# A change to a kernel

A Trainium2 kernel in Tile. Each change is traced through the code before it is run; then its result is given, and at the end why.

## The inputs

From the reference program:

~~~python
D_MODEL = 1024
BATCH = 1
SEQ = 256
DEPTH = 2
HEAD_DIM = 64
DIL_GROUPS = ((128, 1), (512, 4), (2048, 16))
DIL_HEADS_PER_GROUP = 4
DIL_HEADS = DIL_HEADS_PER_GROUP * len(DIL_GROUPS)
DIL_WIDTH = DIL_HEADS * HEAD_DIM
DIL_OUT = DIL_HEADS_PER_GROUP * HEAD_DIM
HYENA_WIDTH = 512
HYENA_ORDER = 2
HYENA_BANDS = 16
HYENA_EMB = 2 * HYENA_BANDS + 1
HYENA_HIDDEN = 64
HYENA_DECAY_MIN = -math.log(1e-2) / 1.5
HYENA_DECAY_MAX = -math.log(1e-2) / 0.3
SHORT_CONV = 3
HY_IN = (HYENA_ORDER + 1) * HYENA_WIDTH
SWA_Q_HEADS = 8
SWA_KV_HEADS = 2
SWA_RADIUS = 128
SWA_BLOCK = 128
SWA_WIDTH = SWA_Q_HEADS * HEAD_DIM
SWA_IN = (SWA_Q_HEADS + 2 * SWA_KV_HEADS) * HEAD_DIM
N_BRANCHES = 3
GATE_IN = N_BRANCHES * D_MODEL
IN_SPLITS = (3 * DIL_WIDTH, 3 * DIL_WIDTH + HY_IN, 3 * DIL_WIDTH + HY_IN + SWA_IN)
IN_WIDTH = 3 * DIL_WIDTH + HY_IN + SWA_IN + GATE_IN
ROPE_THETA = 10000.0
PEER_HEADS = 8
PEER_KEYS = 128
PEER_EXPERTS = PEER_KEYS * PEER_KEYS
PEER_QUERY = 256
~~~

The reference program's inputs, by name, type and shape:

~~~text
x: float32 [1, 256, 1024]
c: float32 [1, 1024]
w_ada: float32 [2, 1024, 6144]
b_ada: float32 [2, 6144]
w_in: float32 [2, 1024, 7680]
conv_w: float32 [2, 3, 1536]
conv_b: float32 [2, 1536]
hy_w1: float32 [2, 33, 64]
hy_b1: float32 [2, 64]
hy_w2: float32 [2, 64, 64]
hy_b2: float32 [2, 64]
hy_w3: float32 [2, 64, 2048]
hy_freq: float32 [2, 2, 64]
hy_log_decay: float32 [2, 2048]
hy_bias: float32 [2, 2, 512]
attn_sink: float32 [2, 8]
w_branch_a: float32 [2, 256, 1024]
w_branch_b: float32 [2, 512, 1024]
w_branch_c: float32 [2, 512, 1024]
w_out: float32 [2, 1024, 1024]
ln_g: float32 [2, 2, 1024]
ln_b: float32 [2, 2, 1024]
peer_wq: float32 [2, 1024, 2048]
peer_keys: float32 [2, 8, 2, 128, 128]
peer_u: float32 [2, 16384, 1024]
peer_v: float32 [2, 16384, 1024]
~~~

## The kernel

This version passes the check below. Parts that the changes do not touch are left out, as marked.

~~~python
import math
from contextlib import ExitStack
import numpy as np
import concourse.bass as bass
from concourse import mybir
F32 = mybir.dt.float32
F32R = mybir.dt.float32r
BF16 = mybir.dt.bfloat16
F16 = mybir.dt.float16
U32 = mybir.dt.uint32
AF = mybir.ActivationFunctionType
ALU = mybir.AluOpType
AX = mybir.AxisListType
PSUM = bass.MemoryType.PSUM
DEPTH = 2
ALPHA = (2 * DEPTH) ** 0.25
# ... lines 17 to 26 stand in the diff
def two_pi_parts():
    c1 = 6.28125
    c2 = float(np.float32(np.round((TWO_PI - c1) * 2.0 ** 21) / 2.0 ** 21))
    c3 = float(np.float32(TWO_PI - c1 - c2))
    return c1, c2, c3
class Stream:
    def __init__(self, nc, raw_pool, part_pool, bufs, ahead):
        self.nc, self.raw_pool, self.part_pool = nc, raw_pool, part_pool
        self.bufs, self.ahead = bufs, ahead
# ... lines 36 to 38 left out
    def add(self, key, ap, split="v"):
        self.items.append((key, ap, split))
    def _load(self):
        while self.n_load < len(self.items):
            i = self.n_load
            j = i - self.bufs
# ... lines 45 to 67 left out
        for _ in range(n):
            if self.n_split < min(self.pos + self.bufs, len(self.items)):
                self._split()
    def get(self, key, ahead=None):
        i = self.pos
        assert self.items[i][0] == key, (self.items[i][0], key)
        self.raw.pop(i - 1, None)
        self.parts.pop(i - 1, None)
        while self.n_split <= min(i + (self.ahead if ahead is None else ahead), len(self.items) - 1):
            if not self._split():
                assert self.n_split > i
                break
        self._load()
        self.pos += 1
        return self.parts[i] if self.items[i][2] else self.raw[i]
class Background:
    def __init__(self):
        self.queue = []
    def add(self, gen):
        self.queue.append(gen)
    def pump(self, n=1):
        for _ in range(n):
            while self.queue:
                try:
                    next(self.queue[0])
                    break
                except StopIteration:
                    self.queue.pop(0)
            if not self.queue:
                return
    def drain(self):
        while self.queue:
            self.pump()
class Trunk:
    def __init__(self, tc, ctx, a, out):
        self.tc, self.ctx, self.a, self.out = tc, ctx, a, out
        nc = self.nc = tc.nc
        self.const = ctx.enter_context(tc.tile_pool(name="const", bufs=1))
        self.keep = ctx.enter_context(tc.tile_pool(name="keep", bufs=1))
        self.rawp = ctx.enter_context(tc.tile_pool(name="rawp", bufs=3))
        self.hip = ctx.enter_context(tc.tile_pool(name="hip", bufs=3))
        self.wk = ctx.enter_context(tc.tile_pool(name="wk", bufs=6))
        self.sm = ctx.enter_context(tc.tile_pool(name="sm", bufs=2))
        self.pj = ctx.enter_context(tc.tile_pool(name="pj", bufs=2, space=PSUM))
        self.bgp = ctx.enter_context(tc.tile_pool(name="bgp", bufs=3, space=PSUM))
        self.op = ctx.enter_context(tc.tile_pool(name="op", bufs=1, space=PSUM))
# ... lines 114 to 126 stand in the diff
        wl = wl.rearrange("p (k n) -> p k n", k=nk)
        for kk in range(nk):
            if kk and mid:
                mid()
            k = k0 + kk
            for T in Ts:
                s = slice(T * 128, T * 128 + 128)
# ... lines 134 to 136 left out
    def feat_mm(self, ps, xh, xl, hl, mid=None):
        wh, wl = hl
        wh = wh.rearrange("p (k n) -> p k n", k=8)
        wl = wl.rearrange("p (k n) -> p k n", k=8)
        for k in range(8):
            if k == 4 and mid:
                mid()
            for j, (m, x) in enumerate(((wh, xh), (wh, xl), (wl, xh))):
                self.nc.tensor.matmul(ps, m[:, k, :], x[:, k, :],
                                      start=(k == 0 and j == 0), stop=(k == 7 and j == 2))
    def rsqrt(self, out, v, eps, tmp):
        nc = self.nc
        nc.vector.tensor_scalar(out=tmp, in0=v, scalar1=eps, scalar2=None, op0=ALU.add)
        nc.scalar.activation(out=tmp, in_=tmp, func=AF.Ln)
        nc.scalar.activation(out=out, in_=tmp, func=AF.Exp, scale=-0.5)
        nc.vector.scalar_tensor_tensor(out=tmp, in0=v, scalar=eps, in1=out, op0=ALU.add, op1=ALU.mult)
        nc.vector.tensor_tensor(out=tmp, in0=tmp, in1=out, op=ALU.mult)
        nc.vector.tensor_scalar(out=tmp, in0=tmp, scalar1=-0.5, scalar2=1.5, op0=ALU.mult, op1=ALU.add)
        nc.vector.tensor_tensor(out=out, in0=out, in1=tmp, op=ALU.mult)
    def setup(self):
        nc, a = self.nc, self.a
        c = self.const
        self.left = ExitStack()
        self.su = self.left.enter_context(self.tc.tile_pool(name="su", bufs=SU))
        self.ada_todo = [(l, j, k, h) for l in range(DEPTH) for j in range(6) for k in range(8) for h in range(2)]
        self.ada_tiles = {}
        self.ada_pos = self.ada_next = 0
        self.ada_done = None
# ... lines 165 to 189 stand in the diff
        self.ul = self.keep.tile([128, 8, 256], F32R, name="ul")
        self.adac = c.tile([128, DEPTH, 6, 8], F32, name="adac")
        self.gbc = None
    def new_x(self):
        self.xctx = ExitStack()
        self.xp = self.xctx.enter_context(self.tc.tile_pool(name="xp", bufs=1, side="right"))
        self.x = self.xp.tile([128, 2, 1024], F32, name="x")
    def plan(self):
        a, st = self.a, self.st
        n2 = (128 - N1 - NG) // 2
        for l in range(DEPTH):
            def tok(*ns):
                for n in ns:
                    for kp in range(4):
                        st.add(("tok", l, n, kp), a["wtok"][l, n, kp], "vg"[kp % 2])
            tok(0, 1, 2, 3, 4, 5)
            for n in range(12):
                st.add(("hyd", l, n), a["whyd"][l, n], "vg"[n % 2])
            tok(6, 7, 10, 11, 8, 9)
            for b in (0, 2, 1):
                for h in range(2):
                    for i in self.br_tiles(b, h):
                        st.add(("br", l, i), a["wbr"][l, i])
# ... lines 213 to 234 left out
    def ada_load(self):
        head = 32
        end = min(self.ada_pos + SU, head) if self.ada_pos < head - 1 else min(self.ada_pos + 2, len(self.ada_todo))
        while self.ada_next < end:
            i = self.ada_next
            l, j, k, h = self.ada_todo[i]
            if i < head:
                t = self.su.tile([128, 512], F32, tag="su", name="su")
            else:
                t = self.sm.tile([128, 512], F32, tag="adaw", name="adaw")
            self.ada_tiles[i] = t
            self.nc.sync.dma_start(out=t, in_=self.a["wada"][l, j, k, h])
            self.ada_next += 1
    def ada(self, until, most=1000):
        nc = self.nc
        while most:
# ... lines 251 to 254 left out
            if self.ada_pos == len(self.ada_todo) or self.ada_todo[self.ada_pos][:2] > until:
                return
            l, j, k, h = self.ada_todo[self.ada_pos]
            self.ada_load()
            w = self.ada_tiles.pop(self.ada_pos)
            self.ada_pos += 1
            most -= 1
            if k == 0 and h == 0:
                self.acc = self.sm.tile([128, 1024], F32, tag="acc", name="acc", bufs=1)
            acc = self.acc[:, h * 512:h * 512 + 512]
            if k == 0:
                nc.vector.tensor_scalar(out=acc, in0=w, scalar1=self.cond[:, 0:1], scalar2=None, op0=ALU.mult)
            else:
                nc.vector.scalar_tensor_tensor(out=acc, in0=w, scalar=self.cond[:, k:k + 1], in1=acc,
                                               op0=ALU.mult, op1=ALU.add)
            if (k, h) == (7, 1):
                self.ada_done = l, j
    def ada_column(self):
# ... lines 273 to 283 stand in the diff
        nc = self.nc
        self.gbc = self.xp.tile([128, 1024], F32, tag="gbc", name="gbc")
        for h in range(2):
            p = self.bp()
            for m in range(4):
                nc.tensor.matmul(p[:, m * 128:m * 128 + 128],
                                 self.adac[:, l, j, h * 4 + m:h * 4 + m + 1].to_broadcast([128, 128]), self.ident,
                                 start=True, stop=True)
            nc.scalar.activation(out=self.gbc[:, h * 512:h * 512 + 512], in_=p, func=AF.Copy)
    def u_columns(self, sc, sh, ln):
        nc = self.nc
        if ln is not None:
            g, b = ln
            a2 = self.sm.tile([128, 8], F32, tag="a2", name="a2")
            b2 = self.sm.tile([128, 8], F32, tag="b2", name="b2")
            nc.gpsimd.tensor_tensor(out=a2, in0=g, in1=sc, op=ALU.mult)
            nc.gpsimd.tensor_tensor(out=b2, in0=b, in1=sc, op=ALU.mult)
            nc.gpsimd.tensor_tensor(out=b2, in0=b2, in1=sh, op=ALU.add)
            sc, sh = a2, b2
        self.ucol = sc, sh
    def u_part(self, T, k, eng=None):
        nc = self.nc
        sc, sh = self.ucol
        ts = slice(T * 128, T * 128 + 128)
        p = self.bp((128, 2, 128))
        t = self.wk.tile([128, 2, 128], F32, tag="wk", name="uft")
        for i in range(2):
            nc.tensor.transpose(p[:, i, :], self.x[:, T, (k + i) * 128:(k + i) * 128 + 128], self.ident)
        for i in range(2):
            a, b = sc[:, k + i:k + i + 1], sh[:, k + i:k + i + 1]
            nc.scalar.activation(out=t[:, i, :] if eng else self.uh[:, k + i, ts], in_=p[:, i, :],
                                 func=AF.Identity, scale=a, bias=b)
# ... lines 316 to 318 left out
        if eng:
            nc.scalar.activation(out=self.uh[:, k:k + 2, ts], in_=t, func=AF.Copy)
        (eng or nc.vector).tensor_tensor(out=self.ul[:, k:k + 2, ts], in0=t,
                                         in1=self.uh[:, k:k + 2, ts].bitcast(F32), op=ALU.subtract)
    def norm_part(self, T, h, acc):
        nc = self.nc
        if h == 0:
            self.stats[T] = self.sm.tile([128, 2, 6], F32, tag="stats", name="stats")
        sl = slice(h * 512, h * 512 + 512)
        t = self.wk.tile([128, 512], F32, tag="wk", name="nt")
        nc.vector.tensor_tensor(out=t, in0=acc, in1=self.gbc[:, sl], op=ALU.mult)
        nc.vector.scalar_tensor_tensor(out=self.x[:, T, sl], in0=self.x[:, T, sl], scalar=ALPHA, in1=t,
                                       op0=ALU.mult, op1=ALU.add)
        nc.vector.bn_stats(out=self.stats[T][:, h, :], in_=self.x[:, T, sl])
    def norm_stats(self, T):
        nc = self.nc
# ... lines 335 to 342 stand in the diff
                                     op0=ALU.subtract, op1=ALU.mult)
    def ln_cols(self, l, s):
        g = self.sm.tile([128, 2, 8], F32, tag="lnc", name="lnc")
        self.load(g, self.a["lncol"][l, s])
        return g[:, 0, :], g[:, 1, :]
    def scale_x(self, l, s):
        nc = self.nc
# ... lines 350 to 355 stand in the diff
                nc.gpsimd.tensor_tensor(out=self.x[:, T, :], in0=self.x[:, T, :], in1=w, op=op)
                yield
    def filters(self, l):
        nc, a = self.nc, self.a
        fwd, F = self.fwd, self.F
        c1, c2, c3 = two_pi_parts()
        with self.tc.tile_pool(name="fil", bufs=1, side="right") as fp:
            zt = fp.tile([33, 256], F32, name="zt")
            self.load(zt, a["zt"])
            w1 = fp.tile([33, 64], F32, name="w1")
# ... lines 366 to 381 stand in the diff
                nc.tensor.matmul(p, wcur, hcur, start=True, stop=True)
                yield
                ar = fp.tile([64, 256], F32, tag="ar", name="ar")
                rd = fp.tile([64, 256], F32, tag="rd", name="rd")
# ... lines 386 to 388 left out
                nc.vector.tensor_scalar(out=rd, in0=rd, scalar1=MAGIC, scalar2=None, op0=ALU.subtract)
                for cc in (c1, c2, c3):
                    nc.vector.scalar_tensor_tensor(out=ar, in0=rd, scalar=-cc, in1=ar, op0=ALU.mult, op1=ALU.add)
                nc.vector.tensor_scalar(out=ar, in0=ar, scalar1=PI_IN, scalar2=-PI_IN, op0=ALU.min, op1=ALU.max)
                h = fp.tile([64, 256], F32, name=f"h{i}")
# ... lines 394 to 401 stand in the diff
                for n in range(4):
                    d, o = divmod(n, 2)
                    p = self.bp()
                    nc.tensor.matmul(p, hcur[:, T * 128:T * 128 + 128], w3[:, n * 512:n * 512 + 512],
                                     start=True, stop=True)
                    dec = hh[:, T, d, o, :]
                    nc.scalar.activation(out=dec, in_=ld[:, n * 512:n * 512 + 512], func=AF.Exp, scale=nt[:, T:T + 1])
# ... lines 409 to 411 left out
                    yield
            nc.vector.tensor_tensor(out=todo[1], in0=todo[0], in1=todo[1], op=ALU.mult)
            nc.vector.memset(hh[0:1, 0, 1, :, :], 0.0)
            yield
# ... lines 416 to 443 stand in the diff
                    for T in range(2):
                        nc.tensor.matmul(p, fwd[:, T, m * 128:m * 128 + 128],
                                         su[:, T, o, :] if m < 2 else hh[:, T, 1, o, :], start=(T == 0), stop=(T == 1))
                    nc.vector.tensor_tensor(out=F[:, o, m, :], in0=p, in1=nb[:, o, :], op=ALU.mult)
                    yield
                p = self.bp((1, 512))
                for T in range(2):
                    nc.tensor.matmul(p, fwd[:, T, 256:257], su[:, T, o, :], start=(T == 0), stop=(T == 1))
                nc.vector.memset(F[0:1, o, 2, :], 0.0)
                nc.scalar.activation(out=F[:, o, 4, :], in_=F[:, o, 0, :], func=AF.Copy)
                nc.vector.tensor_tensor(out=F[0:1, o, 4, :], in0=p, in1=nb[0:1, o, :], op=ALU.mult)
                yield
    def rope(self, ps, T, w):
        nc = self.nc
        n = w // 64
        src = ps[:, 0:w].rearrange("p (h s d) -> p h s d", s=2, d=32)
        cos = self.rcos[:, T, :].unsqueeze(1).to_broadcast([128, n, 32])
        sin = self.rsin[:, T, :].unsqueeze(1).to_broadcast([128, n, 32])
        t1 = self.rpp.tile([128, 512], F32, tag="r1", name="r1")[:, 0:w]
        t2 = self.wk.tile([128, w], F32, tag="wk", name="r2")
        a1 = t1.rearrange("p (h s d) -> p h s d", s=2, d=32)
        a2 = t2.rearrange("p (h s d) -> p h s d", s=2, d=32)
        cos2 = self.rcos[:, T, :].unsqueeze(1).unsqueeze(1).to_broadcast([128, n, 2, 32])
# ... lines 467 to 472 left out
    def rope_chunk(self, n, ps):
# ... lines 474 to 476 left out
        for T in range(2):
# ... lines 478 to 484 left out
        for T, r in enumerate(rs):
# ... lines 486 to 489 left out
            i0 = 0
            while i0 < w // 128:
# ... lines 492 to 505 left out
                i0 = i1
            yield
    def attention(self, l):
# ... lines 509 to 513 left out
        def scores(u):
# ... lines 515 to 541 left out
            else:
# ... lines 543 to 550 left out
                for i in range(4):
                    nc.scalar.activation(out=s[:, i, :], in_=s[:, i, :], func=AF.Exp, scale=0.125,
                                         bias=neg[:, i:i + 1], accum_out=den[:, i:i + 1])
# ... lines 554 to 601 left out
        def store():
            y, hi, lo, b, nb, qt = state.pop("out")
# ... lines 604 to 624 left out
            t = self.wk.tile([128, 256], F32, tag="wk", name="hy")
# ... lines 626 to 640 left out
    def hyena(self, l):
        nc = self.nc
        z, F, fwd, inv, Y = self.z, self.F, self.fwd, self.inv, self.Y
        for o in range(2):
# ... lines 645 to 651 left out
                t = self.wk.tile([128, 512], F32, tag="wk", name="c1")
                t2 = self.wk.tile([128, 512], F32, tag="wk", name="c2")
# ... lines 654 to 669 left out
            else:
                for c0 in range(0, 4, 2):
                    zt = self.wk.tile([128, 2, 256], F32, tag="wk", name="zt1")
# ... lines 673 to 677 left out
                    for c in range(2):
                        nc.scalar.activation(out=zt[:, c, :], in_=p[:, c, :], func=AF.Copy,
                                             scale=self.hb1[:, c0 + c:c0 + c + 1])
# ... lines 681 to 686 left out
                    nc.vector.tensor_tensor(out=zt, in0=zt, in1=self.p2T[:, c0:c0 + 2, :], op=ALU.mult)
                    nc.scalar.activation(out=self.ybh[:, c0:c0 + 2, :], in_=zt, func=AF.Copy)
                    nc.vector.tensor_tensor(out=self.ybl[:, c0:c0 + 2, :], in0=zt,
                                            in1=self.ybh[:, c0:c0 + 2, :].bitcast(F32), op=ALU.subtract)
                    yield
    def open_layer(self, l):
        nc, a = self.nc, self.a
        self.right = ExitStack()
        self.hyp = hp = self.right.enter_context(self.tc.tile_pool(name="hyp", bufs=1, side="right"))
        self.F = hp.tile([128, 2, 5, 512], F32, name="F")
        self.fwd = hp.tile([128, 2, 512], F32, name="fwd")
        self.inv = hp.tile([128, 4, 256], F32, name="inv")
        self.conv = hp.tile([128, 12, 4], F32, name="conv")
        self.hb0 = hp.tile([128, 512], F32, name="hb0")
        self.hb1 = hp.tile([128, 4], F32, name="hb1")
        self.sink = hp.tile([128, 8], F32, name="sink")
        self.rcos = hp.tile([128, 2, 32], F32, name="rcos")
        self.rsin = hp.tile([128, 2, 32], F32, name="rsin")
        gen = self.filters(l)
        next(gen)
# ... lines 707 to 712 stand in the diff
        self.load(self.conv, a["conv"][l])
        self.load(self.inv, a["inv"])
        self.load(self.hb0, a["hy_bias"][l, 0].partition_broadcast(128))
        self.load(self.hb1, a["hb1"][l])
        self.load(self.sink, a["attn_sink"][l].partition_broadcast(128))
    def first_chunk(self, l):
# ... lines 719 to 723 left out
        self.st.run()
        self.u_part(0, 0, nc.gpsimd)
        if l:
            self.norm_part(1, 0, self.vacc[1][0])
        self.st.run()
        self.u_part(0, 2, nc.gpsimd)
        tiles = [self.st.get(("tok", l, 0, kp), 2 - kp) for kp in range(3)]
        ps = self.pair()
        mm = lambda T, kp: self.tok_mm(ps, self.uh, self.ul, tiles[kp], 2 * kp, 2, 8, (T,))
        mm(0, 0)
        if l:
            self.norm_part(1, 1, self.vacc[1][1])
# ... lines 736 to 743 left out
        for kp in range(3):
            mm(1, kp)
            self.st.run()
            if kp < 2:
                self.u_part(1, 4 + 2 * kp)
        self.tok_mm(ps, self.uh, self.ul, self.st.get(("tok", l, 0, 3)), 6, 2, 8)
        return ps
    def mixer(self, l):
        nc, a, tc = self.nc, self.a, self.tc
        with ExitStack() as cx:
# ... lines 754 to 764 stand in the diff
            self.qT = ap.tile([128, 10, 256], F32, name="qT")
            self.kT = ap.tile([128, 14, 256], F32, name="kT")
            nc.gpsimd.memset(self.kT, 0.0)
            self.v = ap.tile([128, 2, 896], F32, name="v")
            self.mask = ap.tile([128, 2, 4, 256], BF16, name="mask")
            if l:
                self.bg.add(self.scale_x(l - 1, 1))
            cr = ExitStack()
            self.rpp = cr.enter_context(tc.tile_pool(name="rpp", bufs=2))
            later = Background()
            for n in range(6):
                if n:
                    ps = self.pair()
                    for kp in range(4):
                        self.tok_mm(ps, self.uh, self.ul, self.st.get(("tok", l, n, kp)), 2 * kp, 2, 8,
                                    mid=self.bg.pump)
                        self.ada((l, 4), 1)
                        self.bg.pump()
                        later.pump()
                later.drain()
                later.add(self.rope_chunk(n, ps))
                later.pump()
            later.drain()
            self.bg.drain()
# ... lines 789 to 801 left out
            def gate(b, h):
                ps = self.pair()
                for kp in range(4):
                    self.tok_mm(ps, self.uh, self.ul, self.st.get(("tok", l, 6 + 2 * b + h, kp)), 2 * kp, 2, 8,
                                mid=self.bg.pump)
                    later.drain()
# ... lines 808 to 814 left out
            for n in range(12):
                p = self.pair()[0][:, 0:256]
                self.feat_mm(p, self.uh, self.ul, self.st.get(("hyd", l, n)), mid=self.bg.pump)
                later.drain()
# ... lines 819 to 825 left out
            later.drain()
            self.bg.drain()
# ... lines 828 to 849 left out
                            t = self.wk.tile([128, 512], F32, tag="wk", name="mt")
# ... lines 851 to 857 left out
            self.bg.drain()
# ... lines 859 to 862 left out
            acc = [[None, None], [None, None]]
# ... lines 864 to 885 left out
            self.st.run()
            self.norm_part(1, 1, acc[1][1])
            self.u_part(0, 0, nc.gpsimd)
            self.u_part(0, 2, nc.gpsimd)
            self.st.run()
# ... lines 891 to 896 left out
    def merge(self, mg, ks):
        nc = self.nc
        for k in ks:
            p = self.bp((128, 2, 256))
            for kk in range(2):
                for T in range(2):
                    nc.tensor.transpose(p[:, kk, T * 128:T * 128 + 128],
                                        mg[:, T, (k + kk) * 128:(k + kk) * 128 + 128], self.ident)
            nc.scalar.activation(out=self.uh[:, k:k + 2, :], in_=p, func=AF.Copy)
            nc.vector.tensor_tensor(out=self.ul[:, k:k + 2, :], in0=p, in1=self.uh[:, k:k + 2, :].bitcast(F32),
# ... lines 907 to 919 stand in the diff
        x1 = tp.tile([128, 2, 16, 16], U32, name="x1")
        xr = tp.tile([128, 2, 16, 16, 16], F16, name="xr")
        best = tp.tile([128, 2, 8, 16], F32, name="best")
        ci = tp.tile([128, 2, 8, 16], U32, name="ci")
# ... lines 924 to 947 stand in the diff
        nc.vector.tensor_scalar(out=m, in0=ci, scalar1=64, scalar2=None, op0=ALU.is_ge)
        for w, (op, n0, n1, off) in enumerate(((ALU.logical_shift_right, 4, 2, 12.0), (ALU.bitwise_and, 15, 3, 0.0))):
            d0 = tp.tile(shape, U32, tag="d0", name="d0")
            d1 = tp.tile(shape, U32, tag="d1", name="d1")
            df = tp.tile(shape, F32, tag="df", name="df")
            nc.vector.tensor_scalar(out=d0, in0=ci, scalar1=n0, scalar2=None, op0=op)
            nc.vector.tensor_scalar(out=d1, in0=ci, scalar1=n1, scalar2=None, op0=op)
# ... lines 955 to 960 stand in the diff
        nc.scalar.activation(out=best, in_=best, func=AF.Exp)
        e12 = tp.tile([128, 2, 16, 16], F32, name="e12")
        for w in range(2):
            full = [128, 16, 16, 16]
            eq = tp.tile(full, F16, tag="eq", name="eq")
            nc.vector.tensor_tensor(out=eq, in0=k[:, w].unsqueeze(2).to_broadcast(full),
                                    in1=jt.unsqueeze(1).to_broadcast(full), op=ALU.is_equal)
            yield
            nc.vector.tensor_tensor(out=eq, in0=eq, in1=xr[:, :, w::2].rearrange("p t h j k -> p (t h) j k"),
                                    op=ALU.mult)
            yield
            for n in (8, 4, 2, 1):
                o = eq[:, :, 0:n, :] if n > 1 else e12[:, w].unsqueeze(2)
                nc.vector.tensor_tensor(out=o, in0=eq[:, :, 0:n, :], in1=eq[:, :, n:2 * n, :], op=ALU.add)
            yield
        nc.vector.tensor_reduce(out=mx, in_=best, op=ALU.add, axis=AX.X)
        nc.vector.reciprocal(out=mx, in_=mx)
        nc.vector.tensor_tensor(out=best, in0=best, in1=mx.unsqueeze(3).to_broadcast(shape), op=ALU.mult)
        for T in range(2):
            p = self.bp((128, 3, 128))
            for i, t in enumerate((e12[:, 0, T * 8:T * 8 + 8], e12[:, 1, T * 8:T * 8 + 8], best[:, T])):
                nc.tensor.transpose(p[:, i, :], t.rearrange("p h k -> p (h k)"), self.ident)
            ts = slice(T * 128, T * 128 + 128)
# ... lines 984 to 990 left out
    def peer(self, l):
        nc, a, tc = self.nc, self.a, self.tc
        last = (l, 5) if l + 1 == DEPTH else (l + 1, 1)
        with ExitStack() as cx:
            pp = cx.enter_context(tc.tile_pool(name="pp", bufs=1))
            self.sel = pp.tile([128, 4, 256, 2], F16, name="sel")
            b1 = pp.tile([128, N1, 256], F32, name="b1")
            with tc.tile_pool(name="tp", bufs=1) as tp:
                keys = tp.tile([128, 2048], F32, name="keys")
                self.load(keys, a["keys"][l])
                sc = tp.tile([128, 2, 16, 128], F32, name="sc")
                sel = self.select(sc, tp)
                self.pend = None
                def score(hp, q, sp):
                    i = hp % 4
                    for T in range(2):
                        nc.tensor.matmul(sp[T][:, i * 128:i * 128 + 128], q[:, T * 128:T * 128 + 128],
                                         keys[:, hp * 128:hp * 128 + 128], start=True, stop=True)
                    if i == 3:
                        for T in range(2):
                            nc.scalar.activation(out=sc[:, T, hp - 3:hp + 1, :].rearrange("p a b -> p (a b)"),
                                                 in_=sp[T], func=AF.Copy)
                    if hp == 3:
                        self.bg.add(sel)
                for hp in range(16):
                    if hp % 4 == 0:
                        sp = self.pair()
                    p = self.bp((128, 256))
                    self.feat_mm(p, self.uh, self.ul, self.st.get(("wq", l, hp)), mid=self.bg.pump)
                    q = self.wk.tile([128, 256], F32, tag="wk", name="q")
                    nc.scalar.activation(out=q, in_=p, func=AF.Copy)
                    if self.pend:
                        score(*self.pend)
                    self.pend = hp, q, sp
                    if hp > 3:
                        self.bg.pump()
                score(*self.pend)
                for i in range(0, N1, 2):
                    p = self.bp((128, 2, 256))
                    for h in range(2):
                        self.u_block(l, i + h, p[:, h, :])
                        self.bg.pump(2)
                    nc.scalar.activation(out=b1[:, i:i + 2, :], in_=p, func=AF.Gelu)
                self.bg.drain()
            nc.sync.dma_start(out=self.spill, in_=self.x)
            self.xctx.close()
            p2c = ExitStack()
            p2 = p2c.enter_context(tc.tile_pool(name="p2", bufs=1))
            b2 = p2.tile([128, 128 - N1, 256], F32, name="b2")
            onehot = {}
            def prepare(s):
                full = [128, 8, 64, 2]
                io = self.iota.rearrange("p (i r) -> p i r", r=2).unsqueeze(1).to_broadcast(full)
                e1, e2, gh, gl = (self.sel[:, j, 8 * s:8 * s + 8, :].unsqueeze(2).to_broadcast(full) for j in range(4))
                B, A, L = (self.wk.tile([128, 8, 128], F16, tag="wk", name="hot") for _ in range(3))
# ... lines 1046 to 1056 left out
            for s in range(NG):
# ... lines 1058 to 1065 left out
                ts = slice(8 * s, 8 * s + 8)
                nc.scalar.activation(out=b2[:, s:, ts], in_=pr[:, N1 + s:, :], func=AF.Copy, scale=1.0 / GATE_UNIT)
                for b, i0, n in ((b1, 0, N1), (b2, N1, s)):
                    if n:
                        nc.vector.scalar_tensor_tensor(out=b[:, 0:n, ts], in0=pr[:, i0:i0 + n, :],
# ... lines 1071 to 1074 left out
                p = self.bp((128, 256))
                self.u_block(l, N1 + s, p)
                n = 8 * s + 8
                nc.scalar.activation(out=p[:, 0:n], in_=p[:, 0:n], func=AF.Gelu)
                if n < 256:
                    nc.scalar.activation(out=b2[:, s, n:256], in_=p[:, n:256], func=AF.Gelu)
                late = s, p
            weigh(*late)
            self.vacc, self.vlast = [self.pair(), self.pair()], []
# ... lines 1084 to 1089 stand in the diff
                nc.scalar.activation(out=h, in_=src, func=AF.Copy)
                nc.vector.tensor_tensor(out=w, in0=src, in1=h.bitcast(F32), op=ALU.subtract)
                ready[pair] = (h, w)
            prep(0, b1[:, 0:2, :])
            for p in range(len(vseq)):
                if p < n2:
                    i = N1 + NG + 2 * p
                    ps = self.bp((128, 2, 256))
                    for h in range(2):
                        self.u_block(l, i + h, ps[:, h, :])
                    ge = self.wk.tile([128, 2, 256], F32, tag="wk", name="ge")
                    nc.scalar.activation(out=ge, in_=ps, func=AF.Gelu)
                    nc.vector.tensor_tensor(out=ge, in0=ge, in1=b2[:, i - N1:i - N1 + 2, :], op=ALU.mult)
                    prep(i // 2, ge)
                elif p + 1 < len(vseq):
                    v = vseq[p + 1]
                    prep(v, b1[:, 2 * v:2 * v + 2, :] if 2 * v < N1 else b2[:, 2 * v - N1:2 * v - N1 + 2, :])
                ph, pl = ready.pop(vseq[p])
                for j in range(2):
                    n = 2 * p + j
                    left = 2 * len(vseq) - 1 - n
                    vh, vl = self.st.get(("v", l, 2 * vseq[p] + j), left if left < 3 else None)
                    if left < 3:
                        self.vlast.append((ph[:, j], pl[:, j], vh, vl))
                    else:
# ... lines 1115 to 1131 stand in the diff
            s = slice(T * 128, T * 128 + 128)
            for h in hs:
                w = slice(h * 512, h * 512 + 512)
                for c, (x, v) in enumerate(((ph, vh), (pl, vh), (ph, vl))):
                    self.nc.tensor.matmul(self.vacc[T][h], x[:, s], v[:, w], start=start and c == 0,
                                          stop=stop and c == 2)
    def end_experts(self):
        for T in range(2):
            for h in range(2):
                for i, t in enumerate(self.vlast):
                    self.v_mm(*t, (T,), (h,), False, i == len(self.vlast) - 1)
                if T == 0:
                    self.norm_part(T, h, self.vacc[T][h])
    def finish(self):
        nc = self.nc
        l = DEPTH - 1
        with self.tc.tile_pool(name="fin", bufs=1) as fp:
            g, b = (fp.tile([128, 1024], F32, name=n) for n in "gb")
            self.load(g, self.a["ln"][l, 1, 0].partition_broadcast(128))
# ... lines 1151 to 1167 stand in the diff
        self.plan()
        for l in range(DEPTH):
            self.mixer(l)
            self.peer(l)
        self.finish()
# ... lines 1173 to 1177 left out
def constants():
    f32 = np.float32
    S, HD = 256, 64
# ... lines 1181 to 1184 left out
    idx = np.arange(S, dtype=f32)
    t = (idx / f32(S - 1)).astype(f32)
    w = (f32(2.0 * math.pi) * idx / f32(S)).astype(f32)
# ... lines 1188 to 1261 left out
~~~

## The check

Each version is built for the chip and then run in the instruction-level simulator with its race detector on. The run must end, and the outputs must be finite and agree with the reference within bounds. A version can fail by a data race, a semaphore race, a deadlock, NaN or inf, wrong values, a read of memory that it has not written, or a refusal by the build. The simulator fills memory that was never written with NaN and refuses most reads of bytes that still belong to an earlier tile. Tile gives a tile its slot at its first write; tiles of one tag take their slots in the order in which the code first writes them, while other ready work may be reordered; a deadlock over slots is found when the kernel is built.

## Change 1, to the kernel above

~~~diff
--- before.py
+++ after.py
@@ -17,10 +17,11 @@
 LN_EPS = 1e-5
 NEG = -1e30
 LOWEST = -3.0e38
-N1 = 24
+N1 = 28
 NG = 32
 GATE_UNIT = 32768.0
 SU = 20
+RSQRT_GUESS = float(0x5F3759DF)
 TWO_PI = 2.0 * math.pi
 PI_IN = 3.1415925
 MAGIC = 12582912.0
@@ -114,13 +115,14 @@
         self.st = Stream(nc, self.rawp, self.hip, 3, 2)
         self.bg = Background()
         self.stats = {}
+        self.loader = nc.scalar
     def pair(self):
         t = self.pj.tile([128, 2, 512], F32, tag="pj", name="pj")
         return [t[:, 0, :], t[:, 1, :]]
     def bp(self, shape=(128, 512)):
         return self.bgp.tile(list(shape), F32, tag="bg", name="bg")
     def load(self, t, ap):
-        self.nc.scalar.dma_start(out=t, in_=ap)
+        self.loader.dma_start(out=t, in_=ap)
     def tok_mm(self, psums, xh, xl, hl, k0, nk, K, Ts=(0, 1), mid=None):
         wh, wl = hl
         wh = wh.rearrange("p (k n) -> p k n", k=nk)
@@ -165,25 +167,19 @@
         cc = c.tile([128, 8], F32, name="cc")
         self.load(cc, a["c"])
         self.new_x()
+        self.ada_load()
         self.open_layer(0)
-        self.ada_load()
-        self.ident = c.tile([128, 128], F32, name="ident")
-        self.load(self.ident, a["ident"])
-        self.bcol = c.tile([128, DEPTH, 6, 8], F32, name="bcol")
-        self.load(self.bcol, a["bada"])
-        self.load(self.x, a["x"].rearrange("(T p) d -> p T d", p=128))
-        it = self.wk.tile([128, 128], F32, tag="wk", name="iota32")
-        self.load(it, a["iota"])
         self.cond = c.tile([128, 8], F32, name="cond")
         e = c.tile([128, 8], F32, name="ce")
         nc.scalar.activation(out=e, in_=cc, func=AF.Exp, scale=-1.0)
         nc.vector.tensor_scalar(out=e, in0=e, scalar1=1.0, scalar2=None, op0=ALU.add)
         nc.vector.reciprocal(out=e, in_=e)
         nc.vector.tensor_tensor(out=self.cond, in0=cc, in1=e, op=ALU.mult)
-        self.iota = c.tile([128, 128], F16, name="iota")
-        nc.scalar.activation(out=self.iota, in_=it, func=AF.Copy)
-        self.ones = c.tile([128, 1], F32, name="ones")
-        nc.vector.memset(self.ones, 1.0)
+        self.ident = c.tile([128, 128], F32, name="ident")
+        self.load(self.ident, a["ident"])
+        self.bcol = c.tile([128, DEPTH, 6, 8], F32, name="bcol")
+        self.load(self.bcol, a["bada"])
+        self.load(self.x, a["x"].rearrange("(T p) d -> p T d", p=128))
         dp = self.ctx.enter_context(self.tc.tile_pool(name="dp", bufs=1, space=bass.MemoryType.DRAM))
         self.spill = dp.tile([128, 2, 1024], F32, name="spill")
         self.uh = self.keep.tile([128, 8, 256], F32R, name="uh")
@@ -273,11 +269,13 @@
         nc = self.nc
         l, j = self.ada_done
         self.ada_done = None
-        p = self.bp((128, 8))
-        for m in range(8):
-            nc.tensor.matmul(p[:, m:m + 1], self.acc[:, m * 128:m * 128 + 128], self.ones, start=True, stop=True)
         t = self.adac[:, l, j, :]
-        nc.vector.tensor_tensor(out=t, in0=p, in1=self.bcol[:, l, j, :], op=ALU.add)
+        for h in range(2):
+            p = self.bp((128, 4, 128))
+            for m in range(4):
+                nc.tensor.transpose(p[:, m, :], self.acc[:, (h * 4 + m) * 128:(h * 4 + m) * 128 + 128], self.ident)
+            nc.vector.tensor_reduce(out=t[:, h * 4:h * 4 + 4], in_=p, op=ALU.add, axis=AX.X)
+        nc.vector.tensor_tensor(out=t, in0=t, in1=self.bcol[:, l, j, :], op=ALU.add)
         if j in (1, 4):
             nc.vector.tensor_scalar(out=t, in0=t, scalar1=1.0, scalar2=None, op0=ALU.add)
     def gate_row(self, l, j):
@@ -335,8 +333,18 @@
         m = self.sm.tile([128, 2], F32, tag="mv", name="mv")
         nc.vector.bn_aggr(out=m, in_=self.stats[T])
         r = self.sm.tile([128, 2], F32, tag="rs", name="rs")
-        self.rsqrt(r[:, 0:1], m[:, 1:2], LN_EPS, r[:, 1:2])
-        return m[:, 0:1], r[:, 0:1]
+        v, t = m[:, 1:2], self.sm.tile([128, 1], F32, tag="rt", name="rt")
+        y = r[:, 0:1]
+        nc.vector.tensor_scalar(out=v, in0=v, scalar1=LN_EPS, scalar2=None, op0=ALU.add)
+        nc.vector.tensor_scalar(out=t.bitcast(U32), in0=v.bitcast(U32), scalar1=1, scalar2=None,
+                                op0=ALU.logical_shift_right)
+        nc.vector.tensor_scalar(out=y.bitcast(U32), in0=t.bitcast(U32), scalar1=-1.0, scalar2=RSQRT_GUESS,
+                                op0=ALU.mult, op1=ALU.add)
+        for _ in range(4):
+            nc.vector.tensor_tensor(out=t, in0=y, in1=y, op=ALU.mult)
+            nc.vector.scalar_tensor_tensor(out=t, in0=t, scalar=-0.5, in1=v, op0=ALU.mult, op1=ALU.mult)
+            nc.vector.scalar_tensor_tensor(out=y, in0=t, scalar=1.5, in1=y, op0=ALU.add, op1=ALU.mult)
+        return m[:, 0:1], y
     def norm_end(self, T):
         m, r = self.norm_stats(T)
         self.nc.vector.tensor_scalar(out=self.x[:, T, :], in0=self.x[:, T, :], scalar1=m, scalar2=r,
@@ -350,6 +358,7 @@
         for i, op in enumerate((ALU.mult, ALU.add)):
             w = self.xp.tile([128, 1024], F32, tag="gbc", name="lnrow")
             nc.gpsimd.dma_start(out=w, in_=self.a["ln"][l, s, i].partition_broadcast(128))
+            yield
             yield
             yield
             for T in range(2):
@@ -366,16 +375,16 @@
             self.load(w1, a["hy_w1"][l])
             w2 = fp.tile([64, 64], F32, name="w2")
             self.load(w2, a["hy_w2"][l])
-            w3 = fp.tile([64, 2048], F32, name="w3")
-            self.load(w3, a["hy_w3"][l])
             col = fp.tile([64, 4], F32, name="col")
             self.load(col, a["hycol"][l])
             nt = fp.tile([128, 2], F32, name="nt")
             self.load(nt, a["negt"])
+            yield
+            w3 = fp.tile([64, 2048], F32, name="w3")
+            self.load(w3, a["hy_w3"][l])
             ld = fp.tile([128, 2048], F32, name="ld")
             self.load(ld, a["log_decay"][l].partition_broadcast(128))
             yield
-            nc.scalar.activation(out=ld, in_=ld, func=AF.Exp)
             hcur, wcur = zt, w1
             for i in range(2):
                 p = self.bp((64, 256))
@@ -394,8 +403,10 @@
                 nc.scalar.activation(out=h, in_=ar, func=AF.Sin)
                 yield
                 hcur, wcur = h, w2
+            nc.scalar.activation(out=ld, in_=ld, func=AF.Exp)
             ones = fp.tile([128, 128], F32, name="ones128")
             nc.vector.memset(ones, 1.0)
+            yield
             hh = fp.tile([128, 2, 2, 2, 512], F32, name="hh")
             todo = None
             for T in range(2):
@@ -416,28 +427,27 @@
             nb = fp.tile([128, 2, 512], F32, name="nb")
             def square(i):
                 o, T, d = i // 4, i // 2 % 2, i % 2
-                sq = fp.tile([128, 512], F32, tag="sq", name="sq", bufs=2)
+                sq = fp.tile([128, 512], F32, tag="sq", name="sq", bufs=3)
                 nc.scalar.activation(out=sq, in_=hh[:, T, d, o, :], func=AF.Square)
                 return sq
-            def add_parts(T, o):
-                nc.gpsimd.tensor_tensor(out=su[:, T, o, :], in0=hh[:, T, 0, o, :], in1=hh[:, T, 1, o, :], op=ALU.add)
-                nc.gpsimd.tensor_tensor(out=hh[:, T, 1, o, :], in0=hh[:, T, 0, o, :], in1=hh[:, T, 1, o, :],
-                                        op=ALU.subtract)
             su = ld.rearrange("p (t o n) -> p t o n", t=2, o=2)
-            norms = [self.bp(), self.bp()]
-            sq = square(0)
-            yield
-            for i in range(8):
-                o = i // 4
-                nxt = square(i + 1) if i < 7 else None
-                nc.tensor.matmul(norms[o], ones, sq, start=(i % 4 == 0), stop=(i % 4 == 3))
-                sq = nxt
-                if i % 2:
-                    add_parts(i // 2 % 2, o)
+            for o in range(2):
+                sq = square(4 * o)
                 yield
-                if i % 4 == 3:
-                    self.rsqrt(nb[:, o, :], norms[o], 1e-12, fp.tile([128, 512], F32, tag="rt", name="rt"))
-            yield
+                for i in range(1, 4):
+                    nxt = square(4 * o + i)
+                    yield
+                    nc.vector.tensor_tensor(out=sq, in0=sq, in1=nxt, op=ALU.add)
+                for T in range(2):
+                    h0, h1 = hh[:, T, 0, o, :], hh[:, T, 1, o, :]
+                    nc.gpsimd.tensor_tensor(out=su[:, T, o, :], in0=h0, in1=h1, op=ALU.add)
+                    nc.gpsimd.tensor_tensor(out=h1, in0=h0, in1=h1, op=ALU.subtract)
+                yield
+                p = self.bp()
+                nc.tensor.matmul(p, ones, sq, start=True, stop=True)
+                yield
+                self.rsqrt(nb[:, o, :], p, 1e-12, fp.tile([128, 512], F32, tag="rt", name="rt"))
+                yield
             for o in range(2):
                 for m in range(4):
                     p = self.bp()
@@ -707,6 +717,11 @@
         self.bg.add(gen)
     def layer_loads(self, l):
         a = self.a
+        if l == 0:
+            it = self.wk.tile([128, 128], F32, tag="wk", name="iota32")
+            self.load(it, a["iota"])
+            self.iota = self.const.tile([128, 128], F16, name="iota")
+            self.nc.gpsimd.tensor_copy(self.iota, it)
         self.load(self.fwd, a["fwd"])
         self.load(self.rcos, a["rcos"])
         self.load(self.rsin, a["rsin"])
@@ -754,11 +769,11 @@
             if l == 0:
                 while self.ada_pos < 32:
                     self.ada((0, 1), 2)
-                    if self.ada_pos == 8:
-                        self.layer_loads(0)
-                    self.bg.pump()
+                    if self.ada_pos % 4 == 0:
+                        self.bg.pump()
                 self.ada((0, 1))
                 self.left.close()
+                self.layer_loads(0)
             ps = self.first_chunk(l)
             ca = ExitStack()
             ap = ca.enter_context(tc.tile_pool(name="attp", bufs=1))
@@ -907,13 +922,18 @@
                                     op=ALU.subtract)
     def u_block(self, l, i, p):
         self.feat_mm(p, self.uh, self.ul, self.st.get(("u", l, i)))
-    def top16(self, vals, idx, src):
-        nc = self.nc
-        nc.vector.max(out=vals[:, 0:8], in_=src)
-        nc.vector.max_index(out=idx[:, 0:8], in_max=vals[:, 0:8], in_values=src)
-        nc.vector.match_replace(out=src, in_to_replace=vals[:, 0:8], in_values=src, imm_value=LOWEST)
-        nc.vector.max(out=vals[:, 8:16], in_=src)
-        nc.vector.max_index(out=idx[:, 8:16], in_max=vals[:, 8:16], in_values=src)
+    def top16(self, *args):
+        nc = self.nc
+        for v, i, s in args:
+            nc.vector.max(out=v[:, 0:8], in_=s)
+        for v, i, s in args:
+            nc.vector.max_index(out=i[:, 0:8], in_max=v[:, 0:8], in_values=s)
+        for v, i, s in args:
+            nc.vector.match_replace(out=s, in_to_replace=v[:, 0:8], in_values=s, imm_value=LOWEST)
+        for v, i, s in args:
+            nc.vector.max(out=v[:, 8:16], in_=s)
+        for v, i, s in args:
+            nc.vector.max_index(out=i[:, 8:16], in_max=v[:, 8:16], in_values=s)
     def select(self, sc, tp):
         nc = self.nc
         v1 = tp.tile([128, 2, 16, 16], F32, name="v1")
@@ -924,24 +944,29 @@
         jt = tp.tile([128, 16, 16], F16, name="jt")
         mx = tp.tile([128, 2, 8], F32, name="gmx")
         nc.scalar.activation(out=jt, in_=self.iota[:, 0:16].unsqueeze(2).to_broadcast([128, 16, 16]), func=AF.Copy)
+        def spread(g, T):
+            nc.scalar.activation(out=xr[:, T, 4 * g:4 * g + 4].rearrange("p h j k -> p (h j) k"),
+                                 in_=x1[:, T, 4 * g:4 * g + 4, :].rearrange("p h j -> p (h j)").unsqueeze(2)
+                                 .to_broadcast([128, 64, 16]), func=AF.Copy)
         for g in range(4):
             for hp in range(4 * g, 4 * g + 4):
+                self.top16(*((v1[:, T, hp, :], x1[:, T, hp, :], sc[:, T, hp, :]) for T in range(2)))
+                yield
+                if g and hp % 4 == 1:
+                    spread(g - 1, 0)
+                    spread(g - 1, 1)
+            cand = [tp.tile([128, 2, 112], F32, tag="cand", name="cand", bufs=2) for T in range(2)]
+            for c0, i0, ni, nj in ((0, 0, 4, 16), (64, 4, 12, 4)):
                 for T in range(2):
-                    self.top16(v1[:, T, hp, :], x1[:, T, hp, :], sc[:, T, hp, :])
-                    yield
-            for T in range(2):
-                nc.scalar.activation(out=xr[:, T, 4 * g:4 * g + 4].rearrange("p h j k -> p (h j) k"),
-                                     in_=x1[:, T, 4 * g:4 * g + 4, :].rearrange("p h j -> p (h j)").unsqueeze(2)
-                                     .to_broadcast([128, 64, 16]), func=AF.Copy)
-                cand = tp.tile([128, 2, 112], F32, tag="cand", name="cand", bufs=2)
-                a, b = v1[:, T, 4 * g:4 * g + 4:2, :], v1[:, T, 4 * g + 1:4 * g + 4:2, :]
-                for c0, i0, ni, nj in ((0, 0, 4, 16), (64, 4, 12, 4)):
-                    nc.vector.tensor_tensor(out=cand[:, :, c0:c0 + ni * nj].rearrange("p h (i j) -> p h i j", i=ni),
+                    a, b = v1[:, T, 4 * g:4 * g + 4:2, :], v1[:, T, 4 * g + 1:4 * g + 4:2, :]
+                    nc.vector.tensor_tensor(out=cand[T][:, :, c0:c0 + ni * nj]
+                                            .rearrange("p h (i j) -> p h i j", i=ni),
                                             in0=a[:, :, i0:i0 + ni].unsqueeze(3).to_broadcast([128, 2, ni, nj]),
                                             in1=b[:, :, 0:nj].unsqueeze(2).to_broadcast([128, 2, ni, nj]), op=ALU.add)
-                for i in range(2):
-                    self.top16(best[:, T, 2 * g + i, :], ci[:, T, 2 * g + i, :], cand[:, i, :])
-                    yield
+            for i in range(2):
+                h = 2 * g + i
+                self.top16(*((best[:, T, h, :], ci[:, T, h, :], cand[T][:, i, :]) for T in range(2)))
+                yield
         shape = [128, 2, 8, 16]
         m = tp.tile(shape, F32, name="late")
         k = tp.tile([128, 2, 16, 16], F16, name="k12")
@@ -955,6 +980,7 @@
             nc.vector.scalar_tensor_tensor(out=df, in0=d1, scalar=off, in1=d0, op0=ALU.subtract, op1=ALU.subtract)
             nc.vector.tensor_tensor(out=df, in0=df, in1=m, op=ALU.mult)
             nc.vector.tensor_tensor(out=k[:, w].rearrange("p (t h) k -> p t h k", t=2), in0=df, in1=d0, op=ALU.add)
+            spread(3, w)
             yield
         nc.vector.tensor_copy(mx, best[:, :, :, 0])
         nc.vector.tensor_tensor(out=best, in0=best, in1=mx.unsqueeze(3).to_broadcast(shape), op=ALU.subtract)
@@ -1084,6 +1110,7 @@
             n2 = (128 - N1 - NG) // 2
             vseq = self.vseq()
             ready = {}
+            scale = Background()
             def prep(pair, src):
                 h = self.wk.tile([128, 2, 256], F32R, tag="wk", name="Ph")
                 w = self.wk.tile([128, 2, 256], F32R, tag="wk", name="Pl")
@@ -1115,17 +1142,20 @@
                         self.v_mm(ph[:, j], pl[:, j], vh, vl, range(2), range(2), n == 0, False)
                         self.ada(last, 1)
                         self.bg.pump()
+                        scale.pump()
                 if vseq[p] == (N1 + NG) // 2 - 1:
                     p2c.close()
                     self.new_x()
-                    nc.sync.dma_start(out=self.x, in_=self.spill)
-                    self.bg.add(self.scale_x(l, 0))
+                    self.loader = nc.gpsimd
+                    self.load(self.x, self.spill)
+                    scale.add(self.scale_x(l, 0))
                     if l + 1 < DEPTH:
                         self.lnc = self.ln_cols(l, 1)
                         self.open_layer(l + 1)
                         self.layer_loads(l + 1)
+                    self.loader = nc.scalar
             self.ada(last)
-            self.bg.drain()
+            scale.drain()
             self.gate_row(l, 5)
     def v_mm(self, ph, pl, vh, vl, Ts, hs, start, stop):
         for T in Ts:
@@ -1151,17 +1181,23 @@
             self.load(b, self.a["ln"][l, 1, 1].partition_broadcast(128))
             self.end_experts()
             out = self.out.rearrange("(T p) d -> p T d", p=128)
-            for T in range(2):
-                if T:
-                    for h in range(2):
-                        self.norm_part(T, h, self.vacc[T][h])
-                m, r = self.norm_stats(T)
-                for h in range(2):
-                    s = slice(h * 512, h * 512 + 512)
-                    x = self.x[:, T, s]
-                    nc.vector.scalar_tensor_tensor(out=x, in0=x, scalar=m, in1=g[:, s], op0=ALU.subtract, op1=ALU.mult)
-                    nc.vector.scalar_tensor_tensor(out=x, in0=x, scalar=r, in1=b[:, s], op0=ALU.mult, op1=ALU.add)
-                    nc.sync.dma_start(out=out[:, T, s], in_=x)
+            m, r = self.norm_stats(0)
+            x = self.x[:, 0, :]
+            mr = fp.tile([128, 1], F32, name="mr")
+            nc.vector.scalar_tensor_tensor(out=mr, in0=m, scalar=-1.0, in1=r, op0=ALU.mult, op1=ALU.mult)
+            nc.scalar.activation(out=x, in_=x, func=AF.Identity, scale=r, bias=mr)
+            nc.gpsimd.tensor_tensor(out=x, in0=x, in1=g, op=ALU.mult)
+            nc.gpsimd.tensor_tensor(out=x, in0=x, in1=b, op=ALU.add)
+            nc.scalar.dma_start(out=out[:, 0, :], in_=x)
+            for h in range(2):
+                self.norm_part(1, h, self.vacc[1][h])
+            m, r = self.norm_stats(1)
+            for h in range(2):
+                s = slice(h * 512, h * 512 + 512)
+                x = self.x[:, 1, s]
+                nc.vector.scalar_tensor_tensor(out=x, in0=x, scalar=m, in1=g[:, s], op0=ALU.subtract, op1=ALU.mult)
+                nc.vector.scalar_tensor_tensor(out=x, in0=x, scalar=r, in1=b[:, s], op0=ALU.mult, op1=ALU.add)
+                nc.sync.dma_start(out=out[:, 1, s], in_=x)
         self.xctx.close()
     def run(self):
         self.setup()
~~~

### Trace

1. Inventory, in diff order.
 - N1 goes from 24 to 28, and RSQRT_GUESS is new.
 - `loader` selects the DMA queue used by `load`.
 - Setup: `ada_load` moves before `open_layer`; `ident`, `bcol` and `x` load later; `ones` goes; `iota` moves to `layer_loads(0)`.
 - `ada_column`: transposes plus a reduce, tag "bg".
 - `norm_stats`: bit-trick rsqrt on [128,1], new tag "rt" in `sm`.
 - `scale_x`: one more yield.
 - `filters`: loads split by a yield, Exp of `ld` moved, tag "sq" 2 to 3 slots, norm sums reordered.
 - `mixer`: fewer pumps, `layer_loads(0)` after `left.close()`.
 - `top16`/`select`: both T per step, `spread` later, two "cand" tiles per group.
 - `peer`: separate `scale` queue, loads on gpsimd. `finish`: T=0 through ScalarE and GpSimd.

2. N1=28: does an index run out? `b1` is [128,28,256], `b2` [128,100,256]. `range(0,N1,2)` ends at i=26. n2 = (128-28-32)/2 = 34, so i runs from 60 to 126, and `b2` index i-N1 from 32 to 98, pair end 99. The switch pair is 60/2-1 = 29. These close; `vseq` and the block loop are partly left out.

3. Space. With `fil` open beside `attp`, the printed tiles in bytes are roughly: `fil` 51264 (with "sq" 6144), `hyp` 31488, `xp` 12288, `attp` 35840, `rpp` 4096, `keep` 16384, `wk` 12288, `sm` 8768, `const` 1632. `rawp` and `hip` tiles are allocated in lines left out; at 4 KiB raw and 8 KiB split per item they give 36864. The sum is 210912 of about 212,800. With `su` (40960) in place of `attp` and `rpp` it is 211936. It fits narrowly, but the unprinted allocations leave this total unproved, so no refusal follows from it.

4. `ada_column`: `acc` holds per-partition products. Each transpose places column n on partition n, and `tensor_reduce` over X sums 128 values into [128,4]. p is [128,4,128] F32, 2 KiB, one bank. VectorE reads a single PSUM input. `ident` is loaded in setup before the first call. `self.ones` has no remaining reader in printed lines.

5. `norm_stats`: v+eps is in place; bits are shifted right as U32; then t*(-1.0)+1597463007 in fp32. The Trainium skill's VectorE page says integer operands are converted and are exact only below 2^24, so the guess loses a few low bits out of about 2^30. Four steps y=(1.5-0.5vy²)y absorb that. The result is positive, so the U32 write holds.

6. `filters`: is `fwd` read before `layer_loads(0)`? Positions 4, 8, 12, 16 and 32 give five pumps: `w3`/`ld` loads and four for the two Sin stages. The `fwd` matmuls come long after, so the load precedes them. "sq": sq, n1, n2 fill three slots; n1 is free after the first add, so n3 has one. `h1` is overwritten by the subtract only after square(4o+3) has been issued on it, an ordering that Tile tracks. The PSUM tile p across a yield is released by `rsqrt`, which needs nothing issued between.

7. `scale` queue: `scale_x` uses tag "gbc" in the new `xp`; `scale.drain()` precedes `gate_row`, which takes the same tag. `x` from `spill` is a tracked DRAM tile, whichever queue loads it. Unfinished filters stay in `bg` and end at the `mixer`'s `bg.drain()`, before `fil`'s consumers in `hyena`.

8. `finish`: out = (x-m)·r·g+b; `mr` = -m·r, Identity with scale r and bias `mr`, then GpSimd on SBUF tiles only. This agrees with the old form. 

9. `select` pacing: does a step ever reach heads whose scores have not been written? Writers: `score` copies PSUM to `sc[:, T, hp - 3:hp + 1, :]` only when i == 3, that is for hp 3, 7, 11, 15, and runs one iteration late through `self.pend`. So heads 4-7 are written in iteration hp=8, after that iteration's `feat_mm`. The generator is added by score(3) in iteration hp=4.

10. Pumps: `feat_mm(..., mid=self.bg.pump)` pumps once, at k == 4, and `if hp > 3: self.bg.pump()` pumps once at the end. Iteration 4: the mid pump precedes the add, the end pump is pump 1. Iteration 5: pumps 2, 3. Iteration 6: pumps 4, 5. Iteration 7: pumps 6, 7. Iteration 8: pump 8, then score(7).

11. Old steps: each group had 4 heads × 2 T = 8 yields, plus 2 × 2 for candidates, 12 in all. Pump 7 and pump 8 stayed within group 0, so score(7) came first. The 8 pumps per four heads were slower than the 12 steps.

12. New steps: one yield per head for both T, then two for candidates, 6 per group. Pumps 1-4 take heads 0-3. Pump 5 resumes, builds `cand` and does i=0. Pump 6 does i=1. Pump 7 resumes with g=1, hp=4 and issues `nc.vector.max(out=v[:, 0:8], in_=s)` on `sc[:, T, 4, :]`, at the end of iteration 7. The write of heads 4-7 is issued only in iteration 8.

13. Could something else hold the queue back? The mixer drains `bg` in printed lines; a generator added in its left-out tail could shift the count, but none is shown, and the queue is first in, first out. Could Tile reverse the order? It orders accesses as traced, so the later activation becomes a write after the read; nothing makes the read wait for it. In addition, `match_replace` writes those bytes and is later overwritten. `sc` is a fresh tile of pool `tp`, so heads 4 of both T have no writer before that read; the bytes are unwritten or left from earlier pools' tiles.

14. Later groups: six steps against eight pumps moves the reader further ahead, so the same early read recurs for heads 8-15.

15. Weighing: the space total is narrow but unproved. The early read of `sc` follows from printed lines on every schedule, already in layer 0. The forecast is a refused read of memory not yet written; NaN or wrong selections would be the next form of the same fault.

Verdict before the run: it reads memory that it has not written, or goes out of bounds (chance of passing: 5 in 100).

### Result

The version read memory that it had not written, or went out of bounds.

~~~text
RuntimeError: Attempt to read data for sbuf tensor sc_3414 (id: 560) accessed memory that's potentially conflicting with
  - s_2230 (line 527, 
~~~

## Trying a fix

Step 12 found this: the message's `sc_3414` is the score tile, read while bytes still belong to the earlier `s_2230` of line 527, where the message is cut. A repair must tie each group's first read to its `sc` write, whatever the pump count; a gate does so.

~~~diff
--- before.py
+++ after.py
@@ -950,4 +950,6 @@
                                  .to_broadcast([128, 64, 16]), func=AF.Copy)
         for g in range(4):
+            while self.scored < 4 * g + 4:
+                yield
             for hp in range(4 * g, 4 * g + 4):
                 self.top16(*((v1[:, T, hp, :], x1[:, T, hp, :], sc[:, T, hp, :]) for T in range(2)))
@@ -1037,4 +1039,5 @@
                             nc.scalar.activation(out=sc[:, T, hp - 3:hp + 1, :].rearrange("p a b -> p (a b)"),
                                                  in_=sp[T], func=AF.Copy)
+                        self.scored = hp + 1
                     if hp == 3:
                         self.bg.add(sel)
~~~

Group 1 now idles at pumps 7 and 8 and resumes at pump 9, after score(7); groups 2 and 3 wait likewise. Each layer sets `scored` to 4 before adding the generator, so no stale count is seen. All scores precede `self.bg.drain()`, so the gate cannot spin there. No tile is added. The remaining risk is a hidden fault in the layer switch, `norm_stats` or `finish`, which this run may not have reached. Chance of passing: 86 in 100.

The patched version passed the check.

The pass confirms that both printed edits, taken together, end the refused read; the patched version was not run on a chip. The patch cures the fault: each group's first read is now traced after the `score` call that writes its heads. It keeps the paired `top16` steps and gives up only the early start: by the count, pumps 7, 8, 15, 16 and 23 find the gate shut. The try says that a repair must hold whatever the pump count, which is too strict, for the count could be mended instead. Without the end pump under `if hp > 3:`, group 1 would begin at pump 7 in iteration 11, after `score(7)` in iteration 8, and groups 2 and 3 would begin after `score(15)` (by the count, not run).

## Why change 1 failed

Dependencies follow traced order: a later copy waits for an earlier read, never the reverse, so the writing line has to be traced first. Before the change, twelve yields per group protected the same pump lines: group 1 began at pump 13, in iteration 10, after `score(7)` in iteration 8. A chip would rank stale bytes and choose wrong experts (not run).

The trace in hindsight. The forecast was right, by the right cause. Steps 9 to 12, which decided it, hold. Recounted: without the gate, group 2 would start at pump 13, at the end of iteration 10, against a write in iteration 12, and group 3 at pump 19, at the end of iteration 13, against `score(15)` after the loop. So step 14 holds as well; the version before the change has neither early read, and neither has the patched version. The result settles step 13's doubt: no hidden generator delayed the read enough. Step 3's space total leaned on left-out lines; the build got past it. Step 7's queue and step 6's `fil` pacing leaned partly on left-out lines, and the patched version passed with both.

To carry over. When a change alters the yields of a generator that is pumped beside its producer, or the pumps that drive it, recount pumps against yields and check that each read is traced after the write that feeds it.
